# A change to a kernel

A Trainium2 kernel in Tile. Each change is traced through the code before it is run; then its result is given, and at the end why.

## The inputs

From the reference program:

~~~python
D_MODEL = 2048
BATCH = 1
SEQ = 512
DEPTH = 1
CHUNK = 64
EPS = 1e-6
MIN_FORGET = 1e-30
A_VAL = 128
A_KEY = 128
A_VW = D_MODEL // 2
A_HEADS = A_VW // A_VAL
A_KW = A_HEADS * A_KEY
B_WIDTH = D_MODEL // 2
B_WINDOWS = (2, 4, 8, 16)
B_GROUPS = len(B_WINDOWS)
B_GW = B_WIDTH // B_GROUPS
IN_SIZES = (A_KW, A_KW, A_VW, A_VW, B_WIDTH, B_WIDTH, D_MODEL, D_MODEL)
IN_COLS = sum(IN_SIZES)
IN_SPLITS = [int(v) for v in np.cumsum(IN_SIZES)[:-1]]
kernel_name = "hybrid_hgrn2_pool_gated_trunk"
_drawn_inputs = setup_inputs
def setup_inputs(seed: int = 0) -> dict:
    key = jax.random.key(seed)
    ks = jax.random.split(key, 16)
    nrm = jax.random.normal
    f32 = jnp.float32
    return {
        "x": nrm(ks[0], (BATCH, SEQ, D_MODEL), f32),
        "c": nrm(ks[1], (BATCH, D_MODEL), f32),
        "w_ada": nrm(ks[2], (DEPTH, D_MODEL, 3 * D_MODEL), f32) * (0.5 * D_MODEL ** -0.5),
        "b_ada": nrm(ks[3], (DEPTH, 3 * D_MODEL), f32) * 0.02,
        "norm_pre": 1.0 + 0.1 * nrm(ks[4], (DEPTH, D_MODEL), f32),
        "norm_post": 1.0 + 0.1 * nrm(ks[5], (DEPTH, D_MODEL), f32),
        "w_in": nrm(ks[6], (DEPTH, D_MODEL, IN_COLS), f32) * D_MODEL ** -0.5,
        "lower_bounds": nrm(ks[7], (DEPTH, A_KW), f32),
        "hgrn_norm": 1.0 + 0.1 * nrm(ks[8], (DEPTH, A_VW), f32),
        "pool_w": nrm(ks[9], (DEPTH, B_GROUPS, B_GW, B_GW), f32) * B_GW ** -0.5,
        "pool_scale": 1.0 + 0.1 * nrm(ks[10], (DEPTH, B_WIDTH), f32),
        "w_proj_a": nrm(ks[11], (DEPTH, A_VW, D_MODEL), f32) * A_VW ** -0.5,
        "w_proj_b": nrm(ks[12], (DEPTH, B_WIDTH, D_MODEL), f32) * B_WIDTH ** -0.5,
        "w_out": nrm(ks[13], (DEPTH, D_MODEL, D_MODEL), f32) * D_MODEL ** -0.5,
    }
def setup_inputs(seed=0):
    import zlib
    import numpy as np
    out = dict(_drawn_inputs(seed))
    spreads = {}
    factors = {}
    for name, (base, spread) in spreads.items():
        noise = np.random.default_rng([zlib.crc32(name.encode()), seed]).standard_normal(out[name].shape)
        drawn = base * np.exp(spread * noise) if base else spread * noise
        out[name] = __import__('jax').numpy.asarray(drawn.astype(out[name].dtype))
    for name, factor in factors.items():
        out[name] = (out[name] * factor).astype(out[name].dtype)
    return out
~~~

## The kernel

This version passes the check below. Parts that the changes do not touch are left out, as marked.

~~~python
from contextlib import ExitStack, nullcontext
from itertools import cycle
import concourse.bass as bass
import concourse.tile as tile
from concourse import mybir
from concourse.masks import make_identity
from concourse._compat import with_exitstack
F32 = mybir.dt.float32
F32R = mybir.dt.float32r
I32 = mybir.dt.int32
AF = mybir.ActivationFunctionType
ALU = mybir.AluOpType
P = 128
D = 2048
S = 512
KT = D // P
TT = S // P
NH = 8
EPS = 1e-6
MIN_FORGET = 1e-30
CH = 64
LN_SPLIT = 2.0**50
ZA_AT = 2
GATE_PER = 6
D0, D1, D2, D3, D4, D5, D6 = 21, 11, 13, 10, 6, 5, 6
WINDOWS = (2, 4, 8, 16)
OFF_Q, OFF_F, OFF_V, OFF_ZA = 0, 1024, 2048, 3072
OFF_VB, OFF_ZB, OFF_GA, OFF_GB = 4096, 5120, 6144, 8192
@with_exitstack
def trunk(ctx, tc, x, c, w_ada, b_ada, norm_pre, norm_post, w_in, lower_bounds, hgrn_norm,
          pool_w, pool_scale, w_proj_a, w_proj_b, w_out, out):
    nc = tc.nc
    x, w_ada, w_in, out = x[0], w_ada[0], w_in[0], out[0]
    pool_w, w_proj_a, w_proj_b, w_out = pool_w[0], w_proj_a[0], w_proj_b[0], w_out[0]
    const = ctx.enter_context(tc.tile_pool(name="const", bufs=1))
    act = ctx.enter_context(tc.tile_pool(name="act", bufs=1))
    ring = ctx.enter_context(tc.tile_pool(name="ring", bufs=1))
    small = ctx.enter_context(tc.tile_pool(name="small", bufs=2))
    dram = ctx.enter_context(tc.tile_pool(name="dram", bufs=1, space=bass.MemoryType.DRAM))
    ps = ctx.enter_context(tc.tile_pool(name="ps", bufs=4, space=bass.MemoryType.PSUM))
    stage1 = ctx.enter_context(ExitStack())
    p1 = stage1.enter_context(tc.tile_pool(name="p1", bufs=1, space=bass.MemoryType.PSUM))
    def t_h(name, dt=F32R):
        return act.tile([P, S], dt, tag="h", bufs=32, name=name)
    def t_s(name, dt=F32):
        return act.tile([P, S], dt, tag="s", bufs=32, name=name)
    def t_w(name, n=S, dt=F32):
        return act.tile([P, 544], dt, tag="w", bufs=10, name=name)[:, :n]
    def t_ps(name):
        return ps.tile([P, S], F32, tag="ps", name=name)
    def t_p1(tag, name, bufs=1):
        return p1.tile([P, S], F32, tag=tag, bufs=bufs, name=name)
    def t_pg(name):
        return pg.tile([P, S], F32, tag="pg", name=name)
    last_load = [None]
    def load(dst, src):
        if last_load[0] is None:
            d = nc.sync.dma_start(dst, src)
        else:
            with tc.issue_after(last_load[0]):
                d = nc.sync.dma_start(dst, src)
        last_load[0] = ins_of(d)
    last_hi, last_w = [None], [None]
    turn = cycle((0, 1))
    def ins_of(d):
        return getattr(d, "ins", d)
    in_order, last_mm = [False], [None]
    def matmul(o, lhsT, rhs, start, stop):
        if in_order[0] and last_mm[0] is not None:
            with tc.issue_after(last_mm[0]):
                d = nc.tensor.matmul(o, lhsT, rhs, start=start, stop=stop)
        else:
            d = nc.tensor.matmul(o, lhsT, rhs, start=start, stop=stop)
        last_mm[0] = ins_of(d)
    def transpose(o, src):
        with tc.issue_after(last_mm[0]):
            last_mm[0] = ins_of(nc.tensor.transpose(o, src, ident))
    steps, wait, heads_done, late = [], [0], [], []
    def tick(n=1):
        wait[0] -= n
        while steps and wait[0] <= 0:
            try:
                wait[0] += next(steps[0])
            except StopIteration:
                steps.pop(0)
        if not steps:
            wait[0] = 0
    def finish_heads(n):
        while steps and len(heads_done) < n:
            tick(1)
    ident = const.tile([P, P], F32, name="ident")
    make_identity(nc, ident)
    ones_f = t_w("ones_f", P)
    nc.vector.memset(ones_f, 1.0)
    ones = const.tile([P, 1], F32, name="ones")
    nc.vector.memset(ones, 1.0)
    ones_v = const.tile([P, P], F32R, name="ones_v")
    nc.vector.tensor_scalar(ones_v, ones_f, 1.0 / P, None, op0=ALU.mult)
    eps_t = const.tile([P, 1], F32, name="eps_t")
    nc.vector.memset(eps_t, EPS)
    scan_mask = const.tile([P, S], F32, name="scan_mask")
    nc.vector.memset(scan_mask, 1.0)
    nc.vector.memset(scan_mask.rearrange("p (c t) -> p c t", t=CH)[:, :, 0:1], 0.0)
    inv_pos = const.tile([P, 16], F32, name="inv_pos")
    for i in range(16):
        nc.gpsimd.memset(inv_pos[:, i:i + 1], 1.0 / (i + 1))
    def band_mask(name, step, lo, hi, m, nb, alloc=lambda name, n: const.tile([P, n], F32, name=name)):
        t = alloc(name, nb * m)
        nc.gpsimd.memset(t, 1.0)
        v = t.rearrange("p (b r) -> p b r", r=m)
        nc.gpsimd.affine_select(out=v, in_=v, compare_op=ALU.is_ge, fill=0.0, base=-lo,
                                pattern=[[-step, nb], [0, m]], channel_multiplier=1)
        nc.gpsimd.affine_select(out=v, in_=v, compare_op=ALU.is_ge, fill=0.0, base=hi,
                                pattern=[[step, nb], [0, m]], channel_multiplier=-1)
        return t
    masks = {m: [band_mask(f"mask_{m}_{i}", 4 * m, i * m, i * m + m - 1, (3 - i) * m, P // (4 * m)) for i in range(3)]
             for m in (2, 8)}
    mask_pair = const.tile([P, P], F32, name="mask_pair")
    for i in range(2):
        nc.gpsimd.tensor_copy(mask_pair.rearrange("p (b two) -> p b two", two=2)[:, :, i], band_mask(f"mask_pair_{i}", 2, 0, i, 1, CH, t_w))
    vec_in = const.tile([96, P], F32, name="vec_in")
    R_C, R_NP, R_SH, R_SC, R_LB, R_HN, R_PS, NR = 0, 16, 32, 48, 64, 72, 80, 88
    for r0, r1, src in (
        (R_C, R_NP, c), (R_NP, R_SH, norm_pre), (R_SH, R_LB, b_ada[:, 0:2 * D]),
        (R_LB, R_HN, lower_bounds), (R_HN, R_PS, hgrn_norm), (R_PS, NR, pool_scale),
    ):
        nc.scalar.dma_start(vec_in[r0:r1, :], src.rearrange("o (r p) -> (o r) p", p=P))
    def w_piece(name, src, k0, nk, c0, n, eng=None):
        raw = ring.tile([P, nk, n], F32, tag="raw", bufs=4, name=f"{name}_raw")
        load(raw, src[k0 * P:(k0 + nk) * P, c0:c0 + n].rearrange("(k p) n -> p k n", p=P))
        hi = ring.tile([P, nk, n], F32R, tag="whi", bufs=4, name=f"{name}_hi")
        lo = ring.tile([P, nk, n], F32R, tag="wlo", bufs=4, name=f"{name}_lo")
        last_w[0] = ins_of(nc.scalar.copy(hi, raw))
        (eng or (nc.gpsimd if steps and next(turn) else nc.vector)).tensor_sub(lo, raw, hi.bitcast(F32))
        return hi, lo
    def split(name, src, alloc, eng=None):
        hi, lo = alloc(f"{name}_hi", F32R), alloc(f"{name}_lo", F32R)
        last_hi[0] = ins_of(nc.scalar.copy(hi, src))
        (eng or nc.vector).tensor_sub(lo, src, hi.bitcast(F32))
        return hi, lo
    def mm3(o, wh, wl, xh, xl, first, last):
        matmul(o, wh, xh, first, False)
        matmul(o, wh, xl, False, False)
        matmul(o, wl, xh, False, last)
        if in_order[0]:
            tick()
    vp = t_p1("mod", "vec_ps")
    nc.tensor.transpose(vp[:, :NR], vec_in[:NR, :], ident[:NR, :NR])
    vec = const.tile([P, NR], F32, name="vec")
    nc.vector.tensor_copy(vec, vp[:, :NR])
    c_act = const.tile([P, KT], F32, name="c_act")
    c_done = nc.scalar.activation(c_act, vec[:, R_C:R_NP], AF.Silu)
    ada_acc, last_row = {}, [None]
    def ada(k0, rows):
        for k in rows:
            a = (t_h if k0 < 8 else t_s)(f"ada_{k0}_{k}", F32)
            load(a.rearrange("p (s n) -> p s n", s=2),
                 w_ada[k * P:(k + 1) * P, 0:2 * D].rearrange("p (s n) -> p s n", s=2)[:, :, k0 * P:(k0 + 2) * P])
            if k < 2:
                ada_acc[k0, k] = t_p1("acc", f"ada_acc_{k0}_{k}", 2)
            acc = ada_acc[k0, k % 2]
            if k0 == 0 and k % 2 == 0 and k < 13:
                matmul(spin, ident, a, True, True)
            if k < 2:
                last_row[0] = ins_of(nc.vector.tensor_scalar(acc, a, c_act[:, k:k + 1], None, op0=ALU.mult))
            else:
                o = ada_acc[k0] = t_w(f"ada_sum_{k0}") if k == KT - 1 else acc
                last_row[0] = ins_of(nc.vector.scalar_tensor_tensor(o, a, c_act[:, k:k + 1], acc, op0=ALU.mult, op1=ALU.add))
            if k == KT - 1:
                nc.vector.tensor_add(o, o, ada_acc[k0, 0])
    xq = [[t_s(f"x_{t}_{j}") for j in range(4)] for t in range(TT)]
    for t in range(TT):
        for j in range(4):
            load(xq[t][j], x[t * P:(t + 1) * P, j * S:(j + 1) * S])
    spin = t_p1("mod", "spin")
    in_order[0] = True
    ada(0, range(0, 3))
    def rsqrt_of(v, tag, r):
        r0 = small.tile([P, 1], F32, tag=f"{tag}_r", name=f"{tag}_r")
        y = small.tile([P, 1], F32, tag=f"{tag}_y", name=f"{tag}_y")
        nc.scalar.activation(r0, v, AF.Sqrt)
        nc.vector.reciprocal(r0, r0)
        nc.vector.scalar_tensor_tensor(y, r0, r0, v, op0=ALU.mult, op1=ALU.mult)
        nc.vector.tensor_scalar(y, y, -0.5, 1.5, op0=ALU.mult, op1=ALU.add)
        nc.vector.tensor_mul(r, r0, y)
    g_base = const.tile([P, KT], F32, name="g_base")
    nc.vector.scalar_tensor_tensor(g_base, vec[:, R_SC:R_LB], 1.0, vec[:, R_NP:R_SH], op0=ALU.add, op1=ALU.mult)
    warm = small.tile([P, 1], F32, tag="warm", name="warm")
    with tc.issue_after(ins_of(c_done)):
        sqrt_ready = nc.scalar.activation(warm, ones, AF.Sqrt)
    ssx = const.tile([P, TT, 4], F32, name="ssx")
    rx, rx_v, rx_y = (const.tile([P, TT], F32, name=f"rx{n}") for n in ("", "_v", "_y"))
    diag = [const.tile([P, P], F32, name=f"diag_{t}") for t in range(TT)]
    with tc.high_priority():
        for t in range(TT):
            for j in range(4):
                junk = t_w(f"junk_{t}_{j}")
                with tc.issue_after(ins_of(sqrt_ready)):
                    nc.scalar.activation(junk, xq[t][j], AF.Square, accum_out=ssx[:, t, j:j + 1])
        with tc.issue_after(last_row[0]):
            nc.vector.reduce_sum(rx_v, ssx, axis=mybir.AxisListType.X)
            rx_var = nc.vector.tensor_scalar(rx_v, rx_v, 1.0 / D, EPS, op0=ALU.mult, op1=ALU.add)
        nc.scalar.activation(rx, rx_v, AF.Sqrt)
        with tc.issue_after(ins_of(rx_var)):
            ada(0, range(3, 5))
        with tc.issue_after(last_row[0]):
            nc.vector.reciprocal(rx, rx)
            nc.vector.tensor_mul(rx_y, rx, rx)
            nc.vector.tensor_mul(rx_y, rx_y, rx_v)
            nc.vector.tensor_scalar(rx_y, rx_y, -0.5, 1.5, op0=ALU.mult, op1=ALU.add)
            rx_done = nc.vector.tensor_mul(rx, rx, rx_y)
        for t in range(TT):
            nc.scalar.activation(diag[t], ident, AF.Copy, scale=rx[:, t:t + 1])
        with tc.issue_after(ins_of(rx_done)):
            ada(0, range(5, KT))
    hh, hl = [None] * KT, [None] * KT
    def make_h(k0):
        acc = ada_acc[k0]
        mp = t_p1("mod", f"mod_ps_{k0}")
        sh = const.tile([P, 2], F32, name=f"sh_{k0}")
        g = const.tile([P, 2], F32, name=f"g_{k0}")
        for r in range(2):
            for i in (2 + r, r):
                matmul(mp[:, i:i + 1], acc[:, i * P:(i + 1) * P], ones, True, True)
        with tc.high_priority():
            for r in range(2):
                k = k0 + r
                nc.scalar.activation(g[:, r:r + 1], mp[:, 2 + r:3 + r], AF.Identity,
                                     scale=vec[:, R_NP + k:R_NP + k + 1], bias=g_base[:, k:k + 1])
                nc.scalar.activation(sh[:, r:r + 1], mp[:, r:r + 1], AF.Identity, bias=vec[:, R_SH + k:R_SH + k + 1])
        for r in range(2):
            yield
            k = k0 + r
            tp = t_p1("xT", f"xT_{k}")
            for t in range(TT):
                o, xs = tp[:, t * P:(t + 1) * P], xq[t][k // 4][:, (k % 4) * P:(k % 4 + 1) * P]
                if k < 4:
                    matmul(o, xs, diag[t], True, True)
                else:
                    transpose(o, xs)
            with tc.high_priority():
                hh[k], hl[k], hf = t_h(f"h_{k}_hi"), t_h(f"h_{k}_lo"), t_w(f"hf_{k}")
                nc.scalar.activation(hh[k], tp, AF.Identity, scale=g[:, r:r + 1], bias=sh[:, r:r + 1])
                last_hi[0] = ins_of(nc.scalar.activation(hf, tp, AF.Identity, scale=g[:, r:r + 1], bias=sh[:, r:r + 1]))
                nc.gpsimd.tensor_sub(hl[k], hf, hh[k].bitcast(F32))
    def cols(name, src, k0, nk, c0, xh, xl, outs, k_first, k_last, eng=None):
        cols_mm(w_piece(name, src, k0, nk, c0, P * len(outs), eng), k0, nk, xh, xl, outs, k_first, k_last)
    def cols_mm(w, k0, nk, xh, xl, outs, k_first, k_last):
        wh, wl = w
        for m, o in enumerate(outs):
            for r in range(nk):
                k = k0 + r
                mm3(o, wh[:, r, m * P:(m + 1) * P], wl[:, r, m * P:(m + 1) * P],
                    xh[k], xl[k], k == k_first, k == k_last)
    def proj2(name, src, nk, c0, xh, xl, outs):
        for k0 in range(0, nk, 4):
            cols(f"{name}_{k0}", src, k0, 4, c0, xh, xl, outs, 0, nk - 1)
    def in2(name, c0):
        outs = [t_ps(f"{name}_ps0"), t_ps(f"{name}_ps1")]
        proj2(name, w_in, KT, c0, hh, hl, outs)
        return outs
    a_raw, q_t, v_t = [None] * NH, [None] * NH, [[None] * TT for _ in range(2)]
    def evac_f(h, p):
        a_raw[h] = t_s(f"a_{h}")
        nc.scalar.copy(a_raw[h], p)
    def evac_q(h, p):
        q_t[h] = t_s(f"q_{h}")
        nc.scalar.activation(q_t[h], p, AF.Silu)
    def v_half(i):
        outs = [t_ps(f"v_{i}_ps{t}") for t in range(TT)]
        for k0 in range(0, KT, 2):
            wh, wl = w_piece(f"v_{i}_{k0}", w_in, k0, 2, OFF_V + i * S, S)
            for r in range(2):
                k = k0 + r
                for t in range(TT):
                    sl = slice(t * P, (t + 1) * P)
                    matmul(outs[t], hh[k][:, sl], wh[:, r], k == 0, False)
                    matmul(outs[t], hh[k][:, sl], wl[:, r], False, False)
                    matmul(outs[t], hl[k][:, sl], wh[:, r], False, k == KT - 1)
                    tick()
        for t in range(TT):
            v_t[i][t] = t_s(f"v_{i}_{t}")
            if t % 2:
                nc.scalar.copy(v_t[i][t], outs[t])
            else:
                nc.vector.tensor_copy(v_t[i][t], outs[t])
    y_dram = [dram.tile([NH, P, S], F32, name="ya_dram"), dram.tile([NH, P, S], F32, name="yb_dram")]
    sz_a = [None] * NH
    o_sb = [None] * NH
    def hgrn(h):
# ... lines 291 to 293 left out
        kk = t_w(f"k_{h}")
        nc.scalar.activation(kk, a_raw[h], AF.Sigmoid, scale=-1.0)
        nc.vector.tensor_scalar(kk, kk, oml_h, None, op0=ALU.mult)
        nc.vector.tensor_scalar(sg, sg, oml_h, lb_h, op0=ALU.mult, op1=ALU.add)
        nc.vector.tensor_scalar(sg, sg, MIN_FORGET, None, op0=ALU.max)
        l1 = t_w(f"l1_{h}")
        nc.vector.tensor_scalar(l1, sg, 1.0 / LN_SPLIT, None, op0=ALU.min)
        nc.vector.tensor_scalar(sg, sg, 1.0 / LN_SPLIT, None, op0=ALU.max)
        nc.scalar.activation(l1, l1, AF.Ln, scale=LN_SPLIT)
        nc.scalar.activation(sg, sg, AF.Ln)
        nc.vector.tensor_add(l1, l1, sg)
        v2 = lambda t: t.rearrange("p (b two) -> p b two", two=2)
        kp, qp = t_w(f"kp_{h}"), t_w(f"qp_{h}")
        nc.scalar.activation(v2(kp)[:, :, 0], v2(l1)[:, :, 1], AF.Exp, scale=0.5)
# ... lines 308 to 312 left out
        L = sg
# ... lines 314 to 317 left out
        def quarter_operands(m):
            nb = P // (4 * m)
            E = t_w(f"E_{h}_{m}")
# ... lines 321 to 368 left out
        E = t_w(f"E_{h}_{m}")
# ... lines 370 to 376 left out
        T = Lc[:, :, CH - 1]
        R = t_w(f"R_{h}")
        nc.vector.tensor_sub(R.rearrange("p (c t) -> p c t", t=CH), Lc[:, :, CH - 1:CH].to_broadcast([P, 8, CH]), Lc)
        nc.scalar.activation(R, R, AF.Exp)
        G = small.tile([P, 2, 8], F32, tag="G", name=f"G_{h}")
# ... lines 382 to 393 left out
        A = t_w(f"A_{h}")
# ... lines 395 to 399 left out
        def scaled(dst, src, c0, g):
            nc.vector.tensor_mul(dst.rearrange("p (c t) -> p c t", t=CH),
                                 src[:, c0 * CH:c0 * CH + dst.shape[1]].rearrange("p (c t) -> p c t", t=CH),
                                 G[:, g, c0:c0 + dst.shape[1] // CH].unsqueeze(2).to_broadcast([P, dst.shape[1] // CH, CH]))
        X, Y = t_w(f"X_{h}"), t_w(f"Y_{h}")
# ... lines 405 to 428 left out
        V = [v_t[h // 4][t][:, (h % 4) * P:(h % 4 + 1) * P] for t in range(TT)]
# ... lines 430 to 432 left out
        st = t_w(f"state_{h}_sb", P)
# ... lines 434 to 452 left out
        nc.scalar.activation(sq, ms, AF.Sqrt, bias=eps_t)
        def scale():
            nc.vector.reciprocal(sq, sq)
            nc.vector.tensor_mul(o, o, sq)
            o_sb[h] = o
            heads_done.append(h)
# ... lines 459 to 461 left out
    def gate_a(h, p):
        sz = t_w(f"sza_{h}")
        nc.scalar.activation(sz, p, AF.Silu)
        sz_a[h] = sz
    def finish_a(h):
        y = o_sb[h]
        nc.vector.scalar_tensor_tensor(y, y, vec[:, R_HN + h:R_HN + h + 1], sz_a[h], op0=ALU.mult, op1=ALU.mult)
        nc.gpsimd.dma_start(y_dram[0][h], y)
    pooled = [None] * NH
    def pool_tile(i, p):
        w = WINDOWS[i // 2]
        v = t_w(f"vb_{i}", 528)
        nc.vector.memset(v[:, 0:16], 0.0)
        nc.scalar.copy(v[:, 16:528], p)
        cur, n, lo = v, 1, 0
        while n < w:
            nxt = t_w(f"vb_{i}_{n}", 528)
            lo += n
            nc.vector.tensor_add(nxt[:, lo:528], cur[:, lo:528], cur[:, lo - n:528 - n])
            cur, n = nxt, 2 * n
        if w > 1:
            nc.vector.scalar_tensor_tensor(cur[:, 16:16 + w - 1], cur[:, 16:16 + w - 1], float(w),
                                           inv_pos[:, 0:w - 1], op0=ALU.mult, op1=ALU.mult)
        pl = t_w(f"pl_{i}")
        nc.vector.scalar_tensor_tensor(pl, cur[:, 16:528], 1.0 / w, v[:, 16:528], op0=ALU.mult, op1=ALU.subtract)
        pooled[i] = split(f"pl_{i}", pl, t_s)
    def pool_group(gi, zp):
        hi, lo = w_piece(f"pw_{gi}", pool_w[gi], 0, 2, 0, 256)
        for m in range(2):
            i = 2 * gi + m
# ... lines 492 to 494 left out
            for k in range(2):
                ph, pl = pooled[2 * gi + k]
                mm3(mx, hi[:, k, m * P:(m + 1) * P], lo[:, k, m * P:(m + 1) * P], ph, pl, k == 0, k == 1)
            y = t_w(f"yb_{i}")
            nc.vector.scalar_tensor_tensor(y, mx, vec[:, R_PS + i:R_PS + i + 1], sz, op0=ALU.mult, op1=ALU.mult)
            nc.gpsimd.dma_start(y_dram[1][i], y)
    gate = [None] * 4
    def gate_rows(j, k):
        if k == 0:
            gate[j] = t_w(f"gate_{j}")
        t = t_w(f"gw_{j}_{k}")
        load(t, w_ada[k * P:(k + 1) * P, 2 * D + j * S:2 * D + (j + 1) * S])
        if k == 0:
            nc.vector.tensor_scalar(gate[j], t, c_act[:, 0:1], None, op0=ALU.mult)
        else:
            nc.vector.scalar_tensor_tensor(gate[j], t, c_act[:, k:k + 1], gate[j], op0=ALU.mult, op1=ALU.add)
    def gate_finish(j):
        acc = gate[j]
        br = t_w(f"bg_{j}")
        load(br[0:1, :], b_ada[:, 2 * D + j * S:2 * D + (j + 1) * S])
        nc.vector.tensor_add(acc[0:1, :], acc[0:1, :], br[0:1, :])
        np_b = t_w(f"npost_{j}")
        load(np_b, norm_post[:, j * S:(j + 1) * S].to_broadcast([P, S]))
        gp = t_pg(f"gate_ps_{j}")
        hi, lo = split(f"gate_{j}", acc, lambda name, dt: t_w(name, S, dt))
        matmul(gp, ones_v, hi, True, False)
        matmul(gp, ones_v, lo, False, True)
        nc.vector.scalar_tensor_tensor(acc, gp, float(P), np_b, op0=ALU.mult, op1=ALU.mult)
    SETS = {"A": OFF_F, "B": OFF_F + S, "C": OFF_Q}
    gp = nc.gpsimd
    saved, last_sum = {n: [None] * 4 for n in SETS}, [None]
    def spill(name, outs):
        for i, p in enumerate(outs):
            if saved[name][i] is None:
                saved[name][i] = t_s(f"saved_{name}_{i}")
                nc.scalar.copy(saved[name][i], p)
            else:
                last_sum[0] = nc.vector.tensor_add(saved[name][i], p, saved[name][i])
    def x_scale(j):
        for t in range(TT):
            nc.scalar.activation(xq[t][j], xq[t][j], AF.Copy, scale=rx[:, t:t + 1])
    runs = [("A", 0), ("B", 0), ("C", 0, 2), ("A", 2), ("B", 2, 4), ("C", 4), ("A", 4, 6), ("B", 6), ("C", 6, 8),
            ("A", 8, 10), ("B", 8, 10), ("C", 10, 12), ("A", 12, 14), ("B", 12, 14), ("C", 14)]
    chunks = [(r[0], k0, r[1], r[-1] + 1) for r in runs for k0 in r[1:]]
    needs = {}
    for n, ch in enumerate(chunks):
        needs.setdefault(ch[1], n)
    ada_before = {n: [] for n in range(len(chunks) + 1)}
    for k0 in range(2, KT, 2):
        first, last = (needs[k0 - 2] if k0 > 2 else 1) + 1, needs[k0]
        for k in range(KT):
            ada_before[first + k * (last + 1 - first) // KT].append((k0, k))
    AHEAD = 2
    ws, w_ins = [], None
    def next_w():
        n = len(ws)
        for k0, k in ada_before[n] if n < len(chunks) else ():
            with tc.issue_after(ins_of(rx_done)):
                ada(k0, (k,))
        if n < len(chunks):
            name, k0 = chunks[n][:2]
            ws.append((w_piece(f"{name}_{k0}", w_in, k0, 2, SETS[name], S, gp), last_w[0]))
    scale_at = {2: 1, 6: 2, 10: 3}
    for n in range(AHEAD):
        next_w()
    for _ in make_h(0):
        pass
    h_steps = {2: (12, 16, 24), 4: (12, 16, 24)}
    p = None
    for n, (name, k0, k_first, k_last) in enumerate(chunks):
        next_w()
        w, w_ins = ws[n]
        if k0 == k_first:
            p = [t_ps(f"g0_{n}_{i}") for i in range(4)]
        k_next = chunks[n + 1][1] if n + 1 < len(chunks) else 0
        coming, at, done = None, (), 0
        if needs[k_next] == n + 1:
            coming, at = make_h(k_next), h_steps.get(k_next, (0, 4, 16))
        for m, o in enumerate(p):
            for r in range(2):
                k = k0 + r
                while at and done >= at[0]:
                    next(coming, None)
                    at = at[1:]
                mm3(o, w[0][:, r, m * P:(m + 1) * P], w[1][:, r, m * P:(m + 1) * P], hh[k], hl[k], k == k_first, k == k_last)
                done += 3
        for _ in at:
            next(coming, None)
        if k_next in scale_at and coming is not None:
            with tc.issue_after(last_hi[0]):
                x_scale(scale_at[k_next])
        if k0 + 1 == k_last:
            spill(name, p)
    for i in range(4):
        a_raw[i], a_raw[4 + i] = saved["A"][i], saved["B"][i]
        q_t[i] = saved["C"][i]
        nc.scalar.activation(q_t[i], q_t[i], AF.Silu)
    last_add = last_sum[0]
    stage1.close()
    pg = ctx.enter_context(tc.tile_pool(name="pg", bufs=4, space=bass.MemoryType.PSUM, reuse_waits="tile"))
    lb_raw = vec[:, R_LB:R_HN]
    lb = const.tile([P, NH], F32, name="lb")
    oml = const.tile([P, NH], F32, name="oml")
    lb_e = const.tile([P, NH], F32, name="lb_e")
    lb_r = const.tile([P, NH], F32, name="lb_r")
    lb_m = const.tile([P, NH], F32, name="lb_m")
    with tc.issue_after(ins_of(last_add)):
        nc.vector.tensor_copy(lb_m, lb_raw)
    nc.vector.tensor_sub(lb_e, lb_raw, lb_m)
    nc.scalar.activation(lb_e, lb_e, AF.Exp)
    nc.vector.reciprocal(lb_r, lb_e)
    nc.vector.tensor_mul(lb_e, lb_e, lb_r)
    nc.vector.tensor_sub(lb, lb_e, lb_e)
    nc.vector.tensor_scalar(oml, lb, -1.0, 1.0, op0=ALU.mult, op1=ALU.add)
    v_half(0)
    steps += [hgrn(h) for h in range(4)]
# ... lines 611 to 615 left out
    for gi in range(4):
# ... lines 617 to 619 left out
        pool_group(gi, o2)
    sig = [[None] * KT, [None] * KT]
    for b, off in ((0, OFF_GA), (1, OFF_GB)):
        for m in range(0, KT, 2):
            if (b, m) == (0, ZA_AT):
                for h in range(0, NH, 2):
# ... lines 626 to 631 left out
            if (b, m) == (0, ZA_AT + 2):
                finish_heads(NH)
                finish_a(6); finish_a(7)
            first = ZA_AT // 2 + 2
            step = b * KT // 2 + m // 2 - first
            for i in range(max(0, step * GATE_PER), min(4 * KT, (step + 1) * GATE_PER)):
                gate_rows(i // KT, i % KT)
                if i % KT == KT - 1:
                    gate_finish(i // KT)
            for r in range(2):
                sig[b][m + r] = t_s(f"sig{b}_{m + r}")
                nc.scalar.activation(sig[b][m + r], o2[r], AF.Sigmoid)
    yh, yl = [[None] * NH, [None] * NH], [[None] * NH, [None] * NH]
    for b in range(2):
        for k in range(NH):
            y = t_w(f"y{b}_{k}")
            nc.gpsimd.dma_start(y, y_dram[b][k])
            yh[b][k], yl[b][k] = split(f"y{b}_{k}", y, t_h)
    mh, ml = [None] * KT, [None] * KT
    for m in range(0, KT, 2):
        pa = [t_ps(f"pa_{m}"), t_ps(f"pa_{m + 1}")]
        proj2(f"pa{m}", w_proj_a, NH, m * P, yh[0], yl[0], pa)
        pb = [t_pg(f"pb_{m}"), t_pg(f"pb_{m + 1}")]
        proj2(f"pb{m}", w_proj_b, NH, m * P, yh[1], yl[1], pb)
        for r in range(2):
# ... lines 657 to 660 left out
            nc.vector.tensor_add(mg, sa, sb)
            mh[m + r], ml[m + r] = split(f"m_{m + r}", mg, t_s)
    og = [[None] * 4 for _ in range(TT)]
    xr = [[None] * 4 for _ in range(TT)]
    ss = [const.tile([P, 4], F32, name=f"ss_{t}") for t in range(TT)]
    ms3 = [const.tile([P, 1], F32, name=f"ms3_{t}") for t in range(TT)]
    def out_cols(j, split_k, done):
        alloc = t_ps if j % 2 == 0 else t_pg
        outs = [alloc(f"out_{j}_{t}") for t in range(TT)]
        def mm(t, k, r, w):
            sl = slice(t * P, (t + 1) * P)
            matmul(outs[t], mh[k][:, sl], w[0][:, r], k == 0, False)
            matmul(outs[t], mh[k][:, sl], w[1][:, r], False, False)
            matmul(outs[t], ml[k][:, sl], w[0][:, r], False, k == KT - 1)
# ... lines 675 to 690 left out
    def first_sums(t):
        nc.vector.reduce_sum(ms3[t], ss[t][:, 0:3], axis=mybir.AxisListType.X)
        nc.vector.tensor_scalar(ms3[t], ms3[t], 1.0 / D, EPS, op0=ALU.mult, op1=ALU.add)
    def finish(t):
        v = small.tile([P, 1], F32, tag="ro_v", name=f"ro_v_{t}")
        nc.vector.scalar_tensor_tensor(v, ss[t][:, 3:4], 1.0 / D, ms3[t], op0=ALU.mult, op1=ALU.add)
        ro = small.tile([P, 1], F32, tag="ro", name=f"ro_{t}")
        rsqrt_of(v, "ro", ro)
        for j in range(4):
            nc.vector.scalar_tensor_tensor(og[t][j], og[t][j], ro, xr[t][j], op0=ALU.mult, op1=ALU.add)
            (nc.scalar if j % 2 else nc.sync).dma_start(out[t * P:(t + 1) * P, j * S:(j + 1) * S], og[t][j])
# ... lines 702 to 708 left out
_INS = ["x", "c", "w_ada", "b_ada", "norm_pre", "norm_post", "w_in", "lower_bounds", "hgrn_norm",
        "pool_w", "pool_scale", "w_proj_a", "w_proj_b", "w_out"]
_OUTS = [((1, 512, 2048), "float32")]
def kernel(**inputs):
# ... lines 713 to 718 left out
    arrays, args = {}, []
    for name in _INS:
        a = _np.ascontiguousarray(inputs[name])
        arrays[f"in_{name}_dram"] = a
        args.append(nc.dram_tensor(f"in_{name}_dram", a.shape, _mybir.dt.from_np(a.dtype), kind="ExternalInput").ap())
    for i, (shape, dtype) in enumerate(_OUTS):
        dt = _mybir.dt.from_np(_np.dtype(dtype))
        args.append(nc.dram_tensor(f"out_{i}_dram", shape, dt, kind="ExternalOutput").ap())
# ... lines 727 to 732 left out
~~~

## The check

Each version is built for the chip and then run in the instruction-level simulator with its race detector on. The run must end, and the outputs must be finite and agree with the reference within bounds. A version can fail by a data race, a semaphore race, a deadlock, NaN or inf, wrong values, a read of memory that it has not written, or a refusal by the build. The simulator fills memory that was never written with NaN and refuses most reads of bytes that still belong to an earlier tile. Tile gives a tile its slot at its first write; tiles of one tag take their slots in the order in which the code first writes them, while other ready work may be reordered; a deadlock over slots is found when the kernel is built. The race detector takes semaphore waits and drains, with what follows from them, as order. Queue order serves between TensorE's matmuls and transposes, except in the row-tile case below; on another engine it does not order a compute instruction's write after an earlier compute instruction's read, whatever the distance. It also counts as data races, when nothing orders them, two engines on one PSUM bank and 32-partition quadrant, reads included; two matmuls from different row tiles of one tiling mode into one bank and quadrant; and two Pool instructions in which different Q7 cores both read or both write the same 16 partitions, the cores being counted from each operand's start partition. A wait on an engine's compute instruction covers its earlier compute instructions. Most reads of SBUF or PSUM bytes last written under another tensor's name are refused, padding included.

## Change 1, to the kernel above

~~~diff
--- before.py
+++ after.py
@@ -75,6 +75,12 @@
     def transpose(o, src):
         with tc.issue_after(last_mm[0]):
             last_mm[0] = ins_of(nc.tensor.transpose(o, src, ident))
+    chains = {}
+    def then(engine, f, *args, **kw):
+        with tc.issue_after(chains[engine]) if engine in chains else nullcontext():
+            d = f(*args, **kw)
+        chains[engine] = ins_of(d)
+        return d
     steps, wait, heads_done, late = [], [0], [], []
     def tick(n=1):
         wait[0] -= n
@@ -150,31 +156,38 @@
     nc.vector.tensor_copy(vec, vp[:, :NR])
     c_act = const.tile([P, KT], F32, name="c_act")
     c_done = nc.scalar.activation(c_act, vec[:, R_C:R_NP], AF.Silu)
-    ada_acc, last_row = {}, [None]
-    def ada(k0, rows):
+    ada_acc = {}
+    ada_row = {}
+    def ada_load(k0, k):
+        a = ada_row[k0, k] = (t_h if k0 < 8 else t_s)(f"ada_{k0}_{k}", F32)
+        load(a.rearrange("p (s n) -> p s n", s=2),
+             w_ada[k * P:(k + 1) * P, 0:2 * D].rearrange("p (s n) -> p s n", s=2)[:, :, k0 * P:(k0 + 2) * P])
+    def ada_sum(k0, k):
+        a, cs = ada_row.pop((k0, k)), c_act[:, k:k + 1]
+        if k < 2:
+            ada_acc[k0, k] = t_p1("acc", f"ada_acc_{k0}_{k}", 2)
+        acc = ada_acc[k0, k % 2]
+        if k < 2:
+            then("DVE", nc.vector.tensor_scalar, acc, a, cs, None, op0=ALU.mult)
+        else:
+            o = ada_acc[k0] = t_w(f"ada_sum_{k0}") if k == KT - 1 else acc
+            then("DVE", nc.vector.scalar_tensor_tensor, o, a, cs, acc, op0=ALU.mult, op1=ALU.add)
+        if k == KT - 1:
+            then("DVE", nc.vector.tensor_add, o, o, ada_acc[k0, 0])
+    def ada_first(rows):
         for k in rows:
-            a = (t_h if k0 < 8 else t_s)(f"ada_{k0}_{k}", F32)
-            load(a.rearrange("p (s n) -> p s n", s=2),
-                 w_ada[k * P:(k + 1) * P, 0:2 * D].rearrange("p (s n) -> p s n", s=2)[:, :, k0 * P:(k0 + 2) * P])
-            if k < 2:
-                ada_acc[k0, k] = t_p1("acc", f"ada_acc_{k0}_{k}", 2)
-            acc = ada_acc[k0, k % 2]
-            if k0 == 0 and k % 2 == 0 and k < 13:
-                matmul(spin, ident, a, True, True)
-            if k < 2:
-                last_row[0] = ins_of(nc.vector.tensor_scalar(acc, a, c_act[:, k:k + 1], None, op0=ALU.mult))
-            else:
-                o = ada_acc[k0] = t_w(f"ada_sum_{k0}") if k == KT - 1 else acc
-                last_row[0] = ins_of(nc.vector.scalar_tensor_tensor(o, a, c_act[:, k:k + 1], acc, op0=ALU.mult, op1=ALU.add))
-            if k == KT - 1:
-                nc.vector.tensor_add(o, o, ada_acc[k0, 0])
+            if k % 2 == 0 and k < 13:
+                matmul(spin, ident, ada_row[0, k], True, True)
+            ada_sum(0, k)
     xq = [[t_s(f"x_{t}_{j}") for j in range(4)] for t in range(TT)]
     for t in range(TT):
         for j in range(4):
             load(xq[t][j], x[t * P:(t + 1) * P, j * S:(j + 1) * S])
     spin = t_p1("mod", "spin")
     in_order[0] = True
-    ada(0, range(0, 3))
+    for k in range(KT):
+        ada_load(0, k)
+    ada_first(range(0, 3))
     def rsqrt_of(v, tag, r):
         r0 = small.tile([P, 1], F32, tag=f"{tag}_r", name=f"{tag}_r")
         y = small.tile([P, 1], F32, tag=f"{tag}_y", name=f"{tag}_y")
@@ -197,52 +210,50 @@
                 junk = t_w(f"junk_{t}_{j}")
                 with tc.issue_after(ins_of(sqrt_ready)):
                     nc.scalar.activation(junk, xq[t][j], AF.Square, accum_out=ssx[:, t, j:j + 1])
-        with tc.issue_after(last_row[0]):
-            nc.vector.reduce_sum(rx_v, ssx, axis=mybir.AxisListType.X)
-            rx_var = nc.vector.tensor_scalar(rx_v, rx_v, 1.0 / D, EPS, op0=ALU.mult, op1=ALU.add)
-        nc.scalar.activation(rx, rx_v, AF.Sqrt)
-        with tc.issue_after(ins_of(rx_var)):
-            ada(0, range(3, 5))
-        with tc.issue_after(last_row[0]):
-            nc.vector.reciprocal(rx, rx)
-            nc.vector.tensor_mul(rx_y, rx, rx)
-            nc.vector.tensor_mul(rx_y, rx_y, rx_v)
-            nc.vector.tensor_scalar(rx_y, rx_y, -0.5, 1.5, op0=ALU.mult, op1=ALU.add)
-            rx_done = nc.vector.tensor_mul(rx, rx, rx_y)
+        then("DVE", nc.vector.reduce_sum, rx_v, ssx, axis=mybir.AxisListType.X)
+        then("DVE", nc.vector.tensor_scalar, rx_v, rx_v, 1.0 / D, EPS, op0=ALU.mult, op1=ALU.add)
+        then("ACT", nc.scalar.activation, rx, rx_v, AF.Sqrt)
+        ada_first(range(3, 5))
+        then("DVE", nc.vector.reciprocal, rx, rx)
+        then("DVE", nc.vector.tensor_mul, rx_y, rx, rx)
+        then("DVE", nc.vector.tensor_mul, rx_y, rx_y, rx_v)
+        then("DVE", nc.vector.tensor_scalar, rx_y, rx_y, -0.5, 1.5, op0=ALU.mult, op1=ALU.add)
+        then("DVE", nc.vector.tensor_mul, rx, rx, rx_y)
         for t in range(TT):
-            nc.scalar.activation(diag[t], ident, AF.Copy, scale=rx[:, t:t + 1])
-        with tc.issue_after(ins_of(rx_done)):
-            ada(0, range(5, KT))
+            then("ACT", nc.scalar.activation, diag[t], ident, AF.Copy, scale=rx[:, t:t + 1])
+    ada_first(range(5, KT))
     hh, hl = [None] * KT, [None] * KT
-    def make_h(k0):
-        acc = ada_acc[k0]
+    def turned(k):
+        tp = t_p1("xT", f"xT_{k}")
+        for t in range(TT):
+            o, xs = tp[:, t * P:(t + 1) * P], xq[t][k // 4][:, (k % 4) * P:(k % 4 + 1) * P]
+            if k < 4:
+                matmul(o, xs, diag[t], True, True)
+            else:
+                transpose(o, xs)
+        return tp
+    def make_h(k0, between=lambda: None):
+        acc, tp = ada_acc[k0], turned(0) if k0 == 0 else None
+        between()
         mp = t_p1("mod", f"mod_ps_{k0}")
         sh = const.tile([P, 2], F32, name=f"sh_{k0}")
         g = const.tile([P, 2], F32, name=f"g_{k0}")
         for r in range(2):
             for i in (2 + r, r):
                 matmul(mp[:, i:i + 1], acc[:, i * P:(i + 1) * P], ones, True, True)
-        with tc.high_priority():
-            for r in range(2):
-                k = k0 + r
-                nc.scalar.activation(g[:, r:r + 1], mp[:, 2 + r:3 + r], AF.Identity,
-                                     scale=vec[:, R_NP + k:R_NP + k + 1], bias=g_base[:, k:k + 1])
-                nc.scalar.activation(sh[:, r:r + 1], mp[:, r:r + 1], AF.Identity, bias=vec[:, R_SH + k:R_SH + k + 1])
         for r in range(2):
             yield
             k = k0 + r
-            tp = t_p1("xT", f"xT_{k}")
-            for t in range(TT):
-                o, xs = tp[:, t * P:(t + 1) * P], xq[t][k // 4][:, (k % 4) * P:(k % 4 + 1) * P]
-                if k < 4:
-                    matmul(o, xs, diag[t], True, True)
-                else:
-                    transpose(o, xs)
-            with tc.high_priority():
-                hh[k], hl[k], hf = t_h(f"h_{k}_hi"), t_h(f"h_{k}_lo"), t_w(f"hf_{k}")
-                nc.scalar.activation(hh[k], tp, AF.Identity, scale=g[:, r:r + 1], bias=sh[:, r:r + 1])
-                last_hi[0] = ins_of(nc.scalar.activation(hf, tp, AF.Identity, scale=g[:, r:r + 1], bias=sh[:, r:r + 1]))
-                nc.gpsimd.tensor_sub(hl[k], hf, hh[k].bitcast(F32))
+            if k:
+                tp = turned(k)
+            hh[k], hl[k], hf = t_h(f"h_{k}_hi"), t_h(f"h_{k}_lo"), t_w(f"hf_{k}")
+            gr, sr = g[:, r:r + 1], sh[:, r:r + 1]
+            then("ACT", nc.scalar.activation, gr, mp[:, 2 + r:3 + r], AF.Identity,
+                 scale=vec[:, R_NP + k:R_NP + k + 1], bias=g_base[:, k:k + 1])
+            then("ACT", nc.scalar.activation, sr, mp[:, r:r + 1], AF.Identity, bias=vec[:, R_SH + k:R_SH + k + 1])
+            then("ACT", nc.scalar.activation, hh[k], tp, AF.Identity, scale=gr, bias=sr)
+            then("ACT", nc.scalar.activation, hf, tp, AF.Identity, scale=gr, bias=sr)
+            then("POOL", nc.gpsimd.tensor_sub, hl[k], hf, hh[k].bitcast(F32))
     def cols(name, src, k0, nk, c0, xh, xl, outs, k_first, k_last, eng=None):
         cols_mm(w_piece(name, src, k0, nk, c0, P * len(outs), eng), k0, nk, xh, xl, outs, k_first, k_last)
     def cols_mm(w, k0, nk, xh, xl, outs, k_first, k_last):
@@ -522,74 +533,138 @@
         nc.vector.scalar_tensor_tensor(acc, gp, float(P), np_b, op0=ALU.mult, op1=ALU.mult)
     SETS = {"A": OFF_F, "B": OFF_F + S, "C": OFF_Q}
     gp = nc.gpsimd
-    saved, last_sum = {n: [None] * 4 for n in SETS}, [None]
-    def spill(name, outs):
-        for i, p in enumerate(outs):
-            if saved[name][i] is None:
-                saved[name][i] = t_s(f"saved_{name}_{i}")
-                nc.scalar.copy(saved[name][i], p)
-            else:
-                last_sum[0] = nc.vector.tensor_add(saved[name][i], p, saved[name][i])
-    def x_scale(j):
-        for t in range(TT):
-            nc.scalar.activation(xq[t][j], xq[t][j], AF.Copy, scale=rx[:, t:t + 1])
+    saved = {n: [None] * 4 for n in SETS}
     runs = [("A", 0), ("B", 0), ("C", 0, 2), ("A", 2), ("B", 2, 4), ("C", 4), ("A", 4, 6), ("B", 6), ("C", 6, 8),
             ("A", 8, 10), ("B", 8, 10), ("C", 10, 12), ("A", 12, 14), ("B", 12, 14), ("C", 14)]
     chunks = [(r[0], k0, r[1], r[-1] + 1) for r in runs for k0 in r[1:]]
     needs = {}
     for n, ch in enumerate(chunks):
         needs.setdefault(ch[1], n)
-    ada_before = {n: [] for n in range(len(chunks) + 1)}
+    LOAD, LAND, LEAD = 3.0, 24.0, 6.0
+    plan = []
+    def at(time, f, *args):
+        plan.append((time, len(plan), f, args))
+    seq = [("w", 0), ("w", 1)]
     for k0 in range(2, KT, 2):
         first, last = (needs[k0 - 2] if k0 > 2 else 1) + 1, needs[k0]
-        for k in range(KT):
-            ada_before[first + k * (last + 1 - first) // KT].append((k0, k))
-    AHEAD = 2
-    ws, w_ins = [], None
-    def next_w():
-        n = len(ws)
-        for k0, k in ada_before[n] if n < len(chunks) else ():
-            with tc.issue_after(ins_of(rx_done)):
-                ada(k0, (k,))
-        if n < len(chunks):
-            name, k0 = chunks[n][:2]
-            ws.append((w_piece(f"{name}_{k0}", w_in, k0, 2, SETS[name], S, gp), last_w[0]))
+        rows = [("row", k0, k) for k in range(KT)]
+        for n in range(first, last + 1):
+            cut = KT * (n + 1 - first) // (last + 1 - first) - KT * (n - first) // (last + 1 - first)
+            seq += rows[:cut] + [("w", n)]
+            rows = rows[cut:]
+    seq += [("w", n) for n in range(needs[KT - 2] + 1, len(chunks))]
+    land = -12.0
+    ws = [None] * len(chunks)
+    def w_load(n):
+        name, k0 = chunks[n][:2]
+        raw = ring.tile([P, 2, S], F32, tag="raw", bufs=4, name=f"{name}_{k0}_raw")
+        load(raw, w_in[k0 * P:(k0 + 2) * P, SETS[name]:SETS[name] + S].rearrange("(k p) n -> p k n", p=P))
+        ws[n] = raw
+    def w_split(n):
+        name, k0 = chunks[n][:2]
+        hi = ring.tile([P, 2, S], F32R, tag="whi", bufs=4, name=f"{name}_{k0}_hi")
+        lo = ring.tile([P, 2, S], F32R, tag="wlo", bufs=4, name=f"{name}_{k0}_lo")
+        then("ACT", nc.scalar.copy, hi, ws[n])
+        then("POOL", gp.tensor_sub, lo, ws[n], hi.bitcast(F32))
+        ws[n] = hi, lo
+    start, t = [], 0.0
+    for n in range(len(chunks)):
+        start.append(t)
+        t += 24 + (8 if n + 1 < len(chunks) and needs[chunks[n + 1][1]] == n + 1 else 0)
+    need_by = lambda k0: start[needs[k0] - 1] - 4
+    for it in seq:
+        land += LOAD * (2 if it[0] == "w" else 1)
+        at(land - LAND, w_load if it[0] == "w" else ada_load, *it[1:])
+        if it[0] == "w":
+            at(min(land, start[max(it[1] - 1, 0)]), w_split, it[1])
+        else:
+            at(min(land + LEAD, need_by(it[1]) - 3 * (KT - 1 - it[2])), ada_sum, *it[1:])
+    def spill(name, i, p):
+        if saved[name][i] is None:
+            saved[name][i] = t_s(f"saved_{name}_{i}")
+            then("ACT", nc.scalar.copy, saved[name][i], p)
+        else:
+            then("DVE", nc.vector.tensor_add, saved[name][i], p, saved[name][i])
+    def x_scale(j, t):
+        then("ACT", nc.scalar.activation, xq[t][j], xq[t][j], AF.Copy, scale=rx[:, t:t + 1])
+    coming, outs = [None], [None] * 4
+    def h_begin(k0):
+        coming[0] = make_h(k0)
+        next(coming[0])
+    def h_step():
+        next(coming[0], None)
+    def part(n, m, ks):
+        name, k0, k_first, k_last = chunks[n]
+        if outs[m] is None:
+            outs[m] = t_ps(f"g0_{n}_{m}")
+        for k in ks:
+            sl = slice(m * P, (m + 1) * P)
+            mm3(outs[m], ws[n][0][:, k - k0, sl], ws[n][1][:, k - k0, sl], hh[k], hl[k], k == k_first, k == k_last)
+    def part_hi(n):
+        name, k0, k_first, k_last = chunks[n]
+        for m in range(4):
+            if outs[m] is None:
+                outs[m] = t_ps(f"g0_{n}_{m}")
+            sl = slice(m * P, (m + 1) * P)
+            matmul(outs[m], ws[n][0][:, 0, sl], hh[k0], k0 == k_first, False)
+            matmul(outs[m], ws[n][1][:, 0, sl], hh[k0], False, False)
+    def part_lo(n):
+        k0 = chunks[n][1]
+        for m in range(4):
+            matmul(outs[m], ws[n][0][:, 0, m * P:(m + 1) * P], hl[k0], False, False)
+    def end(n, m):
+        spill(chunks[n][0], m, outs[m])
+        outs[m] = None
     scale_at = {2: 1, 6: 2, 10: 3}
-    for n in range(AHEAD):
-        next_w()
-    for _ in make_h(0):
-        pass
-    h_steps = {2: (12, 16, 24), 4: (12, 16, 24)}
-    p = None
     for n, (name, k0, k_first, k_last) in enumerate(chunks):
-        next_w()
-        w, w_ins = ws[n]
-        if k0 == k_first:
-            p = [t_ps(f"g0_{n}_{i}") for i in range(4)]
-        k_next = chunks[n + 1][1] if n + 1 < len(chunks) else 0
-        coming, at, done = None, (), 0
-        if needs[k_next] == n + 1:
-            coming, at = make_h(k_next), h_steps.get(k_next, (0, 4, 16))
-        for m, o in enumerate(p):
-            for r in range(2):
-                k = k0 + r
-                while at and done >= at[0]:
-                    next(coming, None)
-                    at = at[1:]
-                mm3(o, w[0][:, r, m * P:(m + 1) * P], w[1][:, r, m * P:(m + 1) * P], hh[k], hl[k], k == k_first, k == k_last)
-                done += 3
-        for _ in at:
-            next(coming, None)
-        if k_next in scale_at and coming is not None:
-            with tc.issue_after(last_hi[0]):
-                x_scale(scale_at[k_next])
-        if k0 + 1 == k_last:
-            spill(name, p)
+        t, fresh, ends = start[n], needs[k0] == n, k0 + 1 == k_last
+        k_next = chunks[n + 1][1] if n + 1 < len(chunks) else None
+        ahead = k_next is not None and needs[k_next] == n + 1
+        marks = [0, 6, 18] if not fresh else [0, 8, 15] if n else [12, 15, 21]
+        steps1 = [(h_begin, k_next), (h_step,), (h_step,)] if ahead else []
+        parts = []
+        if fresh:
+            parts += [(8, part_hi, n)]
+            if n == 0:
+                parts += [(0, h_step)]
+            parts += [(4, part_lo, n)] + [(3, part, n, m, (k0 + 1,)) for m in range(4)]
+        else:
+            parts += [(6, part, n, m, (k0, k0 + 1)) for m in range(4)]
+        done, m_done = 0, 0
+        for size, f, *args in parts:
+            while steps1 and done >= marks[0]:
+                at(t, *steps1.pop(0))
+                marks.pop(0)
+                t += 8 / 3
+            at(t, f, *args)
+            t += size
+            done += size
+            if f is part and ends:
+                at(t + 0.5, end, n, args[1])
+        for st in steps1:
+            at(t, *st)
+            t += 8 / 3
+        if ahead and k_next in scale_at:
+            for tt in range(TT):
+                at(t + 6 + 4 * tt, x_scale, scale_at[k_next], tt)
+    for time, _, f, args in sorted(plan, key=lambda e: e[:2]):
+        if time < 0:
+            f(*args)
+    idle = t_ps("idle")
+    def spin_on():
+        for i in range(2):
+            matmul(idle, ident, xq[i][3], True, True)
+    coming[0] = make_h(0, spin_on)
+    next(coming[0])
+    spin_on()
+    next(coming[0])
+    for time, _, f, args in sorted(plan, key=lambda e: e[:2]):
+        if time >= 0:
+            f(*args)
     for i in range(4):
         a_raw[i], a_raw[4 + i] = saved["A"][i], saved["B"][i]
         q_t[i] = saved["C"][i]
         nc.scalar.activation(q_t[i], q_t[i], AF.Silu)
-    last_add = last_sum[0]
     stage1.close()
     pg = ctx.enter_context(tc.tile_pool(name="pg", bufs=4, space=bass.MemoryType.PSUM, reuse_waits="tile"))
     lb_raw = vec[:, R_LB:R_HN]
@@ -598,7 +673,7 @@
     lb_e = const.tile([P, NH], F32, name="lb_e")
     lb_r = const.tile([P, NH], F32, name="lb_r")
     lb_m = const.tile([P, NH], F32, name="lb_m")
-    with tc.issue_after(ins_of(last_add)):
+    with tc.issue_after(chains["DVE"]):
         nc.vector.tensor_copy(lb_m, lb_raw)
     nc.vector.tensor_sub(lb_e, lb_raw, lb_m)
     nc.scalar.activation(lb_e, lb_e, AF.Exp)
~~~

### Trace

1. The diff in order.
 - `then(engine, f, ...)` puts each instruction behind the previous one recorded in `chains[engine]`.
 - `ada` is split into `ada_load` (tags `h`/`s`, sync queue) and `ada_sum` (PSUM tag `acc`, 2 bufs; `ada_sum` tile in tag `w`). `ada_first` keeps the `spin` matmuls.
 - The `rx` chain and `diag` go through `then`.
 - `make_h` uses `turned` (PSUM tag `xT`, 1 buf), keeps `mod` (1 buf), and chains its ACT and Pool work.
 - The chunk loop becomes `plan`: `w_load` (`raw`, 4 bufs), `w_split` (`whi`/`wlo`, 4 bufs each), `part*`, `end`, `x_scale`, `h_begin`/`h_step`, sorted by time. `idle` takes one `ps` bank.
 - `lb_m` follows `chains["DVE"]`.

2. Chunk tables. `chunks` has 24 entries: A0 B0 C0 C2 A2 B2 B4 C4 A4 A6 B6 C6 C8 A8 A10 B8 B10 C10 C12 A12 A14 B12 B14 C14. So `needs` is 0:0, 2:3, 4:6, 6:9, 8:12, 10:14, 12:18, 14:20. Each chunk adds 24, plus 8 after n = 2, 5, 8, 11, 13, 17, 19. `start` is 0, 24, 48, 80, 104, 128, 160, 184, 208, 240, 264, 288, 320, 344, 376, 400, 424, 448, 480, 504, 536, 560, 584, 608.

3. Landing times. A `w` adds 6 and a row adds 3, from −12. The `w` lands are w0 −6, w1 0, w2 30, w3 60, w4 81, w5 102, w6 126, w7 147, w8 168, w9 192, w10 213, w11 234, w12 258, w13 288, w14 318, w15 336, w16 354, w17 372, w18 390, w19 420, w20 450, w21 456, w22 462, w23 468. Cross-check for w21: −12 + 22·6 + 112·3 = 456.

4. Can a sum be traced before its load, or a split before its `w_load`? Loads are at land−24. For k0=2, sums are at 44−3(15−k) = −1+3k, with loads at −21+3k for k<8, and row 8 at 9 against 23. For w2 the load is at 6 and the split at min(30, 24) = 24; for w3 36 and 48; for w4 57 and 80. No `pop` meets a missing key and no `ws[n]` is None.

5. Is `ada_acc[k0]` complete at `h_begin`? For k0=2 the last sum is at 44 and `h_begin` at 48; for k0=4, 124 and 128; for k0=14, 450 and 504. The `acc` tiles also turn over in order: k0=4 row 0 is at 69, after 44; k0=6 row 0 at 135, after 124.

6. Generator steps. `next` in `h_begin` runs to the first yield, the first `h_step` does r=0, the second r=1. For `make_h(0, spin_on)`, `turned(0)`, `idle` and `mp` come at the first `next`, r=0 at the second, and the planned `(0, h_step)` gives k=1 after `part_hi(0)`, before `part(0, m, (1,))`. `hh[1]` exists when it is read.

7. Tag `s`: 16 `xq` plus 12 `saved`, with the four j=0 tiles free after `turned(3)`. Rows of k0=8 load from 171 with 8 slots free. Row 8 loads at 201, and the sum of row 0 is also at 201 with the lower index. It fits.

8. Tag `raw`: w23 loads at 444, when w20..w22 are unsplit and w19 was split at 420. Four live tiles, four bufs.

9. Tags `whi`/`wlo`: `w_split(n)` first writes a tile whose slot must come from chunk n−4, released by the last `part` of that chunk. Is that part traced before the split? w4 at 80: chunk 0 ended at 24. w16 at 354: chunk 12 ended at 344. w17 at 372: the m=3 part of chunk 13 is traced at 370, so fine. w18 at 390: the m=3 part of chunk 14 is traced at 397, later than the split. That alone is only a wait: chunk 14 reads `hh[10]`, `hh[11]`, whose ACT and Pool work is traced earlier, and it builds no new h, so PE reaches 397 without ACT work after the split. w19 at 420: m=3 of chunk 15 is at 418. w20 at 450: chunk 16 ended at 448.

10. w21 at `min(land, start[20])` = min(456, 536) = 456 needs the slot of w17, as w17, w18, w19, w20 hold the four. Chunk 17 is C10, k0=10, not fresh, with `ahead` for k0=12, marks [0, 6, 18]. Its plan is:
 - 448 `h_begin(12)`
 - 450.67 part m=0
 - 456.67 `h_step` (k=12)
 - 459.33 part m=1
 - 465.33 part m=2
 - 471.33 `h_step` (k=13)
 - 474 part m=3

11. Does that close a cycle? On ACT, `then("ACT", nc.scalar.copy, hi, ws[n])` for w21 (456) is followed by `hh[12]` and `hf_12` (456.67), each forced behind it by the `issue_after` edge. On PE, `in_order[0]` is True and `transpose` also follows `last_mm[0]`, so `turned(13)` at 471.33 precedes part m=3 at 474. `turned(13)` writes `xT_13`, whose single slot is freed only when ACT has read `xT_12` into `hh[12]` and `hf_12`. So:
 - the copy into `w21` hi waits for the release of w17's `whi`;
 - that release waits for part m=3 of chunk 17;
 - that part is behind `turned(13)`;
 - `turned(13)` waits for `hf_12`;
 - `hf_12` is behind the copy of w21.
 The cycle is closed.

12. Could something break it? Reordering cannot: the ACT and PE orders are explicit edges. A different slot cannot: w18..w20 are used even later, in chunks 18 to 20. `xT` has `bufs=1` by the default of `t_p1`. The first parts m=0..2 also read w17, but m=3 reads `ws[17][0][:, :, 384:512]` of the same tile, so the tile is not released before it.

13. Remaining places. w22 at 462 and w23 at 468 would wait on chunks 18 and 19 likewise. PSUM totals stay at 4 `ps` plus `mod` 1, `acc` 2, `xT` 1, so eight banks. `idle` is last written before `part_hi(0)`, so its bank frees. Operand kinds are those of the former code: Pool's `tensor_sub` reads only SBUF, in `hf`, `hh`, `raw` and `hi`. The lines left out do not bear on chunk 17.

14. Weighing: the cycle at w21 does not depend on timing, since it is made of program-order edges and slot releases, and it is met while the build allocates slots, before any simulated value exists. No earlier refusal was found. The forecast is a deadlock over slots found when the kernel is built.

Verdict before the run: it deadlocks (chance of passing: 4 in 100).

### Result

The version deadlocked.

~~~text
DeadlockException: Deadlock detected!
Tile G_2_3219 (needed by I-3220, InstMemset from kernel.py::393) is waiting for a slot of tag 'G' of pool 'small' (bufs=2); all of that tag's slots are held by G_0_2287, G_1_2742.
Tile B_12_hi_1539 (needed by I-1541, InstTensorCopy from kernel.py::81) is waiting for a slot of tag 'whi' of pool 'ring' (bufs=4); all of that tag's slots are held by A_12_hi_1469, A_14_hi_1528, C_10_hi_1355, C_12_hi_1394.
Tile xT_13_1578 (needed by I-1579, InstMatmult from kernel.py::77) is waiting for a slot of tag 'xT' of pool 'p1' (bufs=1); all of that tag's slots are held by xT_12_1543.
Tile v_0_2_raw_1857 (needed by I-1858, InstDMACopy from kernel.py::61) is waiting for a slot of tag 'raw' of pool 'ring' (bufs=4); all of that tag's slots are held by B_12_raw_1492, B_14_raw_1503, C_14_raw_1514, v_0_0_raw_1827.
If the tiles on a line above must be live at the same time, raise bufs= for their tag or give some of them another tag.
  line 802, in kernel: with _tile.TileContext(nc) as tc:
~~~

## Trying a fix

Steps 10 and 11 found it: `B_12_hi_1539` is w21's `whi` tile, blocked by `C_10_hi_1355`, and `xT_13_1578` is blocked by `xT_12_1543`. The split time ignores ring turnover; it needs a floor at `start[n - 3]`, when chunk n−4 has been traced whole.

~~~diff
--- before.py
+++ after.py
@@ -577,5 +577,6 @@
         at(land - LAND, w_load if it[0] == "w" else ada_load, *it[1:])
         if it[0] == "w":
-            at(min(land, start[max(it[1] - 1, 0)]), w_split, it[1])
+            free = start[it[1] - 3] if it[1] > 3 else -LAND
+            at(max(free, min(land, start[max(it[1] - 1, 0)])), w_split, it[1])
         else:
             at(min(land + LEAD, need_by(it[1]) - 3 * (KT - 1 - it[2])), ada_sum, *it[1:])
~~~

Splits 17, 18, 19, 21, 22 and 23 move to 376, 400, 424, 480, 504 and 536, each after the last part of chunk n−4 and before chunk n. The risk is `raw`, now held longer: w23 loads at 444, after w19's split at 424, so four tiles suffice. Counts for `h`, `s`, `acc` and `xT` do not move. `G` and `v_0_2_raw` should clear as followers. A hidden later fault remains possible, but a pass is likely. Chance of passing: 87 in 100.

The patched version passed the check.

The run confirms the cure: with each split floored at `start[n - 3]` the build finishes, and the `G_2` and `v_0_2_raw` lines go with it; the patched version was not run on a chip. At `start[n - 3]` every part of chunk n−4 has been traced; where that chunk ends a run, its last spill follows 0.5 later, but it reads no `whi` or `wlo` tile. Only the time of `w_split` changes, so loads, sums and parts keep their planned times. Given up are the earlier places of six splits. Those of 17 and 19 already followed their chunks' last parts and 18 was harmless, so their moves were not needed here.

## Why change 1 failed

The rule comes from the code's explicit order plus Tile's slots: a write that reuses a ring slot has to be traced after the slot's last reader, unless nothing that this reader needs is chained behind the write. The earlier kernel also had `bufs=4`, but `next_w` at chunk n split only piece n+2, whose slot was chunk n−2's, already traced.

On a chip. The build stops while the instructions are being ordered, so no program exists and nothing reaches a chip.

The trace in hindsight. Steps 10 and 11 decided it, and they hold: the message names the same pairs of tiles. Recounted, the 24 starts, the `w` landings and chunk 17's times hold, as does the harmless early split of piece 18 (390 against 397). Step 9 did not write out pieces 5 to 15; each of their splits comes after chunk n−4 has ended.

To carry over. When a change schedules buffer writes by an estimated time and also chains instructions per engine, check for each reuse of a slot that its last reader is traced before the new write, and otherwise follow what is chained behind that write.
